# A change to a kernel

A Trainium2 kernel in Tile. Each change is traced through the code before it is run; then its result is given, and at the end why.

## The inputs

From the reference program:

~~~python
D_MODEL = 1024
BATCH = 1
SEQ = 512
DEPTH = 2
DEC_BATCH = 1
DEC_SEQ = 256
PAST_LEN = 128
N_MIXERS = 2
N_FOURIER_LAYERS = (DEPTH + 1) // 2
N_GDN_LAYERS = DEPTH // 2
FNET_GROUP_DIM = 128
FNET_GROUPS = D_MODEL // FNET_GROUP_DIM
GDN_HEAD_DIM = 128
GDN_HEADS = D_MODEL // GDN_HEAD_DIM
GDN_QK_DIM = GDN_HEADS * GDN_HEAD_DIM
GDN_V_DIM = GDN_HEADS * GDN_HEAD_DIM
GDN_QKV_DIM = 2 * GDN_QK_DIM + GDN_V_DIM
GDN_PROJ_DIM = GDN_QKV_DIM + GDN_V_DIM + 4 * GDN_HEADS
CONV_K = 5
CHUNK = 64
FFN_DIM = ((8 * D_MODEL + 3 * 256 - 1) // (3 * 256)) * 256
EPS = 1e-6
kernel_name = 'hybrid_fnet_gdn_adaln_encoder'
_drawn_inputs = setup_inputs
def setup_inputs(seed: int = 0) -> dict:
    key = jax.random.key(seed)
    ks = jax.random.split(key, 24)
    D = D_MODEL
    def nrm(k, shape, scale):
        return jax.random.normal(k, shape, jnp.float32) * scale
    dt = jnp.exp(jax.random.uniform(ks[13], (N_GDN_LAYERS, 2, GDN_HEADS), jnp.float32,
                                    minval=math.log(1e-3), maxval=math.log(1e-1)))
    return {
        'x_prompt': nrm(ks[0], (BATCH, SEQ, D), 1.0),
        'x_sample': nrm(ks[1], (DEC_BATCH, DEC_SEQ, D), 1.0),
        'c_prompt': nrm(ks[2], (BATCH, D), 1.0),
        'c_sample': nrm(ks[3], (DEC_BATCH, D), 1.0),
        'ada_w': nrm(ks[4], (DEPTH, D, 6 * D), 0.5 * D ** -0.5),
        'ada_b': nrm(ks[5], (DEPTH, 6 * D), 0.02),
        'norm_mix_g': 1.0 + nrm(ks[6], (DEPTH, D), 0.02),
        'norm_ffn_g': 1.0 + nrm(ks[7], (DEPTH, D), 0.02),
        'fnet_w': nrm(ks[8], (N_FOURIER_LAYERS, D, D), D ** -0.5),
        'fnet_b': nrm(ks[9], (N_FOURIER_LAYERS, D), 0.02),
        'gdn_w_in': nrm(ks[10], (N_GDN_LAYERS, D, GDN_PROJ_DIM), D ** -0.5),
        'gdn_conv_w': nrm(ks[11], (N_GDN_LAYERS, CONV_K, GDN_QKV_DIM), CONV_K ** -0.5),
        'gdn_a_log': jnp.log(jax.random.uniform(ks[12], (N_GDN_LAYERS, 2, GDN_HEADS), jnp.float32,
                                                minval=1.0, maxval=16.0)),
        'gdn_dt_bias': dt + jnp.log(-jnp.expm1(-dt)),
        'gdn_norm_g': 1.0 + nrm(ks[14], (N_GDN_LAYERS, GDN_HEAD_DIM), 0.02),
        'gdn_w_out': nrm(ks[15], (N_GDN_LAYERS, GDN_V_DIM, D), GDN_V_DIM ** -0.5),
        'ffn_w_gu': nrm(ks[16], (DEPTH, D, 2 * FFN_DIM), D ** -0.5),
        'ffn_w_down': nrm(ks[17], (DEPTH, FFN_DIM, D), FFN_DIM ** -0.5),
        'final_ada_w': nrm(ks[18], (D, 2 * D), 0.5 * D ** -0.5),
        'final_ada_b': nrm(ks[19], (2 * D,), 0.02),
        'final_norm_g': 1.0 + nrm(ks[20], (D,), 0.02),
    }
def setup_inputs(seed=0):
    import zlib
    import numpy as np
    out = dict(_drawn_inputs(seed))
    spreads = {}
    factors = {'norm_mix_g': 7.861,
     'norm_ffn_g': 7.021,
     'fnet_b': 8.0,
     'gdn_norm_g': 25.971,
     'final_norm_g': 9.345,
     'final_ada_b': 2.966}
    for name, (base, spread) in spreads.items():
        noise = np.random.default_rng([zlib.crc32(name.encode()), seed]).standard_normal(out[name].shape)
        drawn = base * np.exp(spread * noise) if base else spread * noise
        out[name] = __import__('jax').numpy.asarray(drawn.astype(out[name].dtype))
    for name, factor in factors.items():
        out[name] = (out[name] * factor).astype(out[name].dtype)
    return out
~~~

## The kernel

This version passes the check below. Parts that the changes do not touch are left out, as marked.

~~~python
import heapq
import math
from contextlib import ExitStack
from functools import partial
import numpy as np
import concourse.bass as bass
import concourse.tile as tile
from concourse import mybir
from concourse._compat import with_exitstack
F32 = mybir.dt.float32
F32R = mybir.dt.float32r
AF = mybir.ActivationFunctionType
ALU = mybir.AluOpType
AX = mybir.AxisListType
PSUM = bass.MemoryType.PSUM
DRAM = bass.MemoryType.DRAM
P = 128
D = 1024
KC = D // P
S0, S1 = 512, 256
T = S0 + S1
NT = T // P
SEGS = ((0, S0), (S0, S1))
FFN = 2816
HC = FFN // P
H = 8
EPS = 1e-6
PARTS = (((0, 4), (4, 4), (8, 4), (12, 4), (16, 4), (20, 2)), ((0, 2), (2, 4), (6, 4), (10, 4), (14, 4), (18, 4)))
HT = T // 2
HK = KC // 2
NEV0, NEV1 = S0 // 4 + 1, S1 // 4 + 1
BASE = 16
WS = 2
XC = (0, 0, 0, 0, 0, 0)
R2G = (3,)
GROUPS = ((S0, T), (0, 2 * P), (2 * P, S0))
YW = 512
PAIRS = (1, 3, 5)
ST = 4
SGB = 3
M7 = 2
WP = 5
LEVELS = (16, 32, 64)
UN = (P + 1) * P
LANES = NT * P // BASE
LSTEP = BASE * (P + 1)
NEGBIG = -1e30
HOPS = (1150.0, 1300.0, 1500.0, 1400.0, 1300.0, 2080.0, 1150.0, 2700.0)
PLACES = (16100.0, 20200.0, 22900.0, 29400.0, 36200.0)
SCAN = 34100.0
_TAB = {}
def _tables():
    cols = {}
    parts = []
    def add(name, a):
        cols[name] = (sum(p.shape[1] for p in parts), a.shape[1])
        parts.append(a.astype(np.float32))
    i = np.arange(P)
    ph = 2 * np.pi * ((i[:, None] * i[None, :]) % P) / P
    add("cosd", np.cos(ph))
    add("sind", np.sin(ph))
    for g, s in ((0, S0), (1, S1)):
        sc = 1.0 / math.sqrt(s * P)
        for kt in range(s // 2 // P):
            t = kt * P + i
            for par in (0, 1):
                cs = np.arange(par, s // 2 + 1, 2)
                ss = np.arange(par if par else 2, s // 2, 2)
                a = 2 * np.pi * ((t[:, None] * cs[None, :]) % s) / s
                b = 2 * np.pi * ((t[:, None] * ss[None, :]) % s) / s
                add(f"seq{g}_{kt}_{par}", np.concatenate([np.cos(a) * sc, np.sin(b) * sc], 1))
    fcols = sum(p.shape[1] for p in parts)
    tri = np.triu(np.ones((P, P)))
    add("tri", tri)
    add("trl", tri.T)
    for b in LEVELS:
        add(f"L{b}", 1.0 * (((i[:, None] // (2 * b)) == (i[None, :] // (2 * b))) & ((i[:, None] // b) != (i[None, :] // b)))
            * (-1.0 if b == LEVELS[-1] else 1.0))
    for b in LEVELS:
        even = ((i // b) % 2 == 0)[:, None]
        add(f"A{b}", np.where(even, tri, tri.T).T)
        add(f"B{b}", np.where(even, tri.T, tri))
    e16 = np.zeros((P, BASE * BASE))
    e16[:] = np.eye(BASE).reshape(1, -1)
    add("eye16", e16)
    tab = np.concatenate(parts, 1)
    _TAB.update(cols=cols, fcols=fcols, tab=np.ascontiguousarray(tab), n=tab.shape[1])
_tables()
COLS = _TAB["cols"]
FCOLS = _TAB["fcols"]
GCOLS = _TAB["n"] - FCOLS
@with_exitstack
def encoder_kernel(
    ctx, tc, x_prompt, x_sample, c_prompt, c_sample, ada_w, ada_b, norm_mix_g, norm_ffn_g, fnet_w, fnet_b,
    gdn_w_in, gdn_conv_w, gdn_a_log, gdn_dt_bias, gdn_norm_g, gdn_w_out, ffn_w_gu, ffn_w_down,
    final_ada_w, final_ada_b, final_norm_g, ident_d, tab_d, y_prompt, y_sample,
):
    nc = tc.nc
    V, A_, G = nc.vector, nc.scalar, nc.gpsimd
    const = ctx.enter_context(tc.tile_pool(name="const", reuse_waits="tile", bufs=1))
    hpool = ctx.enter_context(tc.tile_pool(name="hpool", reuse_waits="tile", bufs=1))
    dram = ctx.enter_context(tc.tile_pool(name="dram", reuse_waits="tile", bufs=1, space=DRAM))
    ident = const.tile([P, P], F32, name="ident")
    nc.sync.dma_start(ident, ident_d)
    ones = const.tile([P, P], F32, name="ones")
    V.memset(ones, 1.0)
    eps = const.tile([P, 1], F32, name="eps")
    V.memset(eps, EPS)
    epsq = const.tile([P, 1], F32, name="epsq")
    V.memset(epsq, P * EPS * EPS)
    def mm(out, lhsT, rhs, start=True, stop=True, **kw):
        return nc.tensor.matmul(out, lhsT, rhs, start=start, stop=stop, **kw)
    def ln_exp_tables(after):
        with tc.issue_after(after.ins):
            return nc.scalar.preload_act_table_set("natural_log_exp_and_others")
    weights = {}
    def weight_pools(stack, order, stg, parts):
        for name in order.split():
            bufs = stg if name == "stg" else parts
            weights[name] = stack.enter_context(tc.tile_pool(name="w" + name, reuse_waits="tile", bufs=bufs, side="right"))
    def split_w(src, into=None):
        n = src.shape[1]
        wh, wl = into or (weights[name].tile([P, HK, P], F32R, name=name) for name in ("wh", "wl"))
        with tc.high_priority():
            A_.copy(wh[:, :n], src)
            V.tensor_tensor(wl[:, :n], src, wh[:, :n].bitcast(F32), ALU.subtract)
        return wh, wl
    def fetch(w2d, k0, kc, m0):
        stg = weights["stg"].tile([P, KC, P], F32, name="stg")
        if m0 is None:
            nc.sync.dma_start(stg[:, :kc, :], w2d[k0 * P : (k0 + 1) * P, : kc * P].rearrange("p (k n) -> p k n", n=P))
        else:
            nc.sync.dma_start(stg[:, :kc, :], w2d[k0 * P : (k0 + kc) * P, m0 : m0 + P].rearrange("(k p) n -> p k n", p=P))
        return stg
    def load_block(w2d, k0, kc, m0):
        stg = fetch(w2d, k0, kc, m0)
        ah, al = [], []
        step = kc if kc <= HK else (kc + 1) // 2
        for a in range(0, kc, step):
            n = min(step, kc - a)
            wh, wl = split_w(stg[:, a : a + n])
            ah += [wh[:, k] for k in range(n)]
            al += [wl[:, k] for k in range(n)]
        return ah, al
    def bank(pool, g=None):
        if pool.name == "ppr1":
            return pool.tile([P, SEGS[g][1]], F32, name=f"pr{g}", bufs=2 - g)
        return pool.tile([P, 512], F32, name="pr")
    def passes(ps, w, ah, al, first=True, **kw):
        kc = len(ah)
        for k in range(kc):
            for n, (a, b) in enumerate(((w[0], ah), (w[0], al), (w[1], ah))):
                last = mm(ps, a[k], b[k], start=(first and k == 0 and n == 0), stop=(k == kc - 1 and n == 2), **kw)
            yield last
    def product(pool, w, ah, al, kc, tick=None):
        out = []
        for g, (lo, ln) in enumerate(SEGS):
            ps = bank(pool, g)[:, :ln]
            for last in passes(ps, w, [a[:, lo : lo + ln] for a in ah[:kc]], [a[:, lo : lo + ln] for a in al[:kc]]):
                if tick:
                    tick(ln * 3 * 0.421, last)
            out.append(ps)
        return out
    def split_to(ah, al, src, eng=None):
        A_.copy(ah, src)
        (eng or V).tensor_tensor(al, src, ah.bitcast(F32), ALU.subtract)
    hh = [hpool.tile([P, T], F32R, name=f"hh{c}") for c in range(KC)]
    hl = [hpool.tile([P, T], F32R, name=f"hl{c}") for c in range(KC)]
    modT = const.tile([P, 14, KC, 2], F32, name="modT")
    biasT = const.tile([P, 14 * KC], F32, name="biasT")
    gT = const.tile([P, 50], F32, name="gT")
    cwT = const.tile([P, 120], F32, name="cwT")
    csT = const.tile([P, KC, 32], F32, name="csT")
    amod = const.tile([P, 5, KC, 2], F32, name="amod")
    def load_rows(wk):
        c16 = wk.tile([16, P], F32, name="c16")
# ... lines 177 to 179 left out
        rows = wk.tile([P, P], F32, name="rows")
        nc.scalar.dma_start(rows[0:96, :], ada_b.rearrange("l (s p) -> (l s) p", p=P))
        nc.scalar.dma_start(rows[96:112, :], final_ada_b.rearrange("(s p) -> s p", p=P))
        rows2 = wk.tile([P, P], F32, name="rows2")
# ... lines 184 to 188 left out
        rows3 = wk.tile([P, P], F32, name="rows3")
        nc.scalar.dma_start(rows3[0:120, :], gdn_conv_w.rearrange("l d (s p) -> (l d s) p", p=P))
        return ld, c16, rows, rows2, rows3
    def setup_c(ps_sm, c16):
        V.memset(csT, 0.0)
        pt = ps_sm.tile([P, 512], F32, name="sm")
        nc.tensor.transpose(pt[:, 0:16], c16, ident[:16, :16])
        V.tensor_copy(csT[:, :, 0:2], pt[:, 0:16].rearrange("p (g k) -> p k g", g=2))
    def setup_rows(ps_sm, rows, rows2, rows3):
        pt = ps_sm.tile([P, 512], F32, name="sm")
        nc.tensor.transpose(pt[:, 16 : 16 + 112], rows[:112, :], ident[:112, :112])
        nc.tensor.transpose(pt[:, 128 : 128 + 49], rows2[:49, :], ident[:49, :49])
        nc.tensor.transpose(pt[:, 256 : 256 + 120], rows3[:120, :], ident[:120, :120])
        V.tensor_copy(biasT, pt[:, 16 : 16 + 112])
        V.tensor_copy(gT[:, :49], pt[:, 128 : 128 + 49])
        V.tensor_copy(cwT, pt[:, 256 : 256 + 120])
    def ada_steps(s, ps_sm, apool):
        w2d, c0 = (ada_w[s // 6], (s % 6) * D) if s < 12 else (final_ada_w, (s - 12) * D)
        ps = ps_sm.tile([P, 512], F32, name="sm")
        for k in range(KC):
            if apool:
                at = apool.tile([P, D], F32, name="at")
            else:
                at = weights["stg"].tile([P, KC, P], F32, name="stg").rearrange("p k n -> p (k n)")
# ... lines 213 to 217 left out
        av = weights["av"].tile([P, 256], F32, name="av")
        V.tensor_copy(av, ps[:, 0:256])
        yield
        pt = ps_sm.tile([P, 512], F32, name="sm")
# ... lines 222 to 230 left out
    def ada(*args):
        for s in args[0]:
            yield from ada_steps(s, *args[1:])
    def advance(gen, n=1000):
        for _ in range(n):
            if next(gen, gen) is gen:
                break
    SH, SC = (0, 3, 6, 9, 12), (1, 4, 7, 10, 13)
    GATE = (2, 5, 8, 11)
    GOFF = (0, 16, 8, 24, 32)
    def make_amod(n):
        V.scalar_tensor_tensor(amod[:, n], modT[:, SC[n]], 1.0,
                               gT[:, GOFF[n] : GOFF[n] + KC].unsqueeze(2).to_broadcast([P, KC, 2]), ALU.add, ALU.mult)
    def rms_scale(xs, psp, sqs, load, pairs=False):
# ... lines 245 to 257 left out
        for g, (lo, ln) in enumerate(SEGS):
# ... lines 259 to 265 left out
    def modulated(n, c, x, rs, t):
        for g, (lo, ln) in enumerate(SEGS):
            V.scalar_tensor_tensor(t[:, lo : lo + ln], x[:, lo : lo + ln], amod[:, n, c, g : g + 1], rs[:, lo : lo + ln],
                                   ALU.mult, ALU.mult)
        return t
    def norm_h(n, xs, psp, wk, load=True):
        make_amod(n)
        rs = rms_scale(xs, psp, lambda: wk.tile([P, T], F32, name="sq", bufs=4), load)
        for c in range(KC):
            t = modulated(n, c, xs[c], rs, wk.tile([P, T], F32, name="nt", bufs=2))
            for g, (lo, ln) in enumerate(SEGS):
                sh = modT[:, SH[n], c, g : g + 1]
                A_.activation(hh[c][:, lo : lo + ln], t[:, lo : lo + ln], AF.Identity, bias=sh)
                V.scalar_tensor_tensor(hl[c][:, lo : lo + ln], t[:, lo : lo + ln], sh, hh[c][:, lo : lo + ln].bitcast(F32),
                                       ALU.add, ALU.subtract)
    def norm_blocks(n, xs, psp, wk, ext, early, load=True, pairs=False):
        def scratch():
            return wk.tile([P, T], F32R, name="g").bitcast(F32)
        make_amod(n)
        rs = rms_scale(xs, psp, scratch, load, pairs)
        eh = hh + [ext.tile([P, T], F32R, name=f"eh{i}") for i in range(6)]
        el = hl + [ext.tile([P, T], F32R, name=f"el{i}") for i in range(6)]
        lo, hi = slice(0, HT), slice(HT, T)
# ... lines 289 to 318 left out
        def half(o, s):
            return [e[:, s] for e in eh[o : o + HK]], [e[:, s] for e in el[o : o + HK]]
        b11 = tuple([e[12 + c // 2][:, (c % 2) * HT : (c % 2 + 1) * HT] for c in range(HK)] for e in (eh, el))
        return {1: b11, 2: half(0, lo), 3: half(0, hi), 5: half(4, lo), 6: half(4, hi), 7: half(8, lo), 4: half(8, hi)}, first
    def gate_up(wgu, ms, blocks, psp, wk):
        def comb(eng, out, a, b, op):
            with tc.high_priority():
                eng.tensor_tensor(out, a, b, op)
        def parts(src):
            wh, wl = split_w(src)
            return [wh[:, k] for k in range(HK)], [wl[:, k] for k in range(HK)]
        def left(m):
# ... lines 331 to 334 left out
            s1 = wk.tile([P, HK, P], F32, name="s1", bufs=WS)
# ... lines 336 to 344 left out
        def keep(dst, ps):
            with tc.high_priority():
                A_.copy(dst, ps[:, :HT])
        def run(jobs):
            gens = [passes(ps[:, :HT], w, *blocks[n], first, skip_group_check=True) for n, w, ps, first in jobs]
            for _ in zip(*gens):
                pass
# ... lines 352 to 367 left out
        sg = [wk.tile([P, T], F32, name="sg", bufs=SGB) for _ in ms]
        up = [wk.tile([P, T], F32, name="up", bufs=2) for _ in ms]
        m7 = [wk.tile([P, HT], F32, name="m7", bufs=M7) for _ in ms]
        px, pw, py = ([bank(psp) for _ in ms] for _ in range(3))
        silu = []
        def gate1(i):
            V.tensor_tensor(sg[i][:, :HT], pw[i][:, :HT], sg[i][:, :HT], ALU.add)
            A_.activation(sg[i][:, :HT], sg[i][:, :HT], AF.Silu)
        def gate2(i):
            silu.append(A_.activation(sg[i][:, HT:], px[i][:, :HT], AF.Silu))
            V.tensor_tensor(sg[i], sg[i], up[i], ALU.mult)
        def up2(i):
            keep(up[i][:, HT:], px[i])
            G.tensor_tensor(up[i][:, HT:], m7[i], up[i][:, HT:], ALU.add)
# ... lines 382 to 387 left out
    def gate_up_whole(wgu, m, plain, psp, wk):
        ws = [load_block(wgu, 0, KC, o + m * P) for o in (0, FFN)]
        ps = [[bank(psp)[:, :HT] for _ in range(2)] for _ in ws]
        gens = [passes(p, w, [a[i][0] for a in plain], [a[i][1] for a in plain], skip_group_check=True)
                for w, pair in zip(ws, ps) for i, p in enumerate(pair)]
        for _ in zip(*gens):
            pass
        sg = wk.tile([P, T], F32, name="sg", bufs=SGB)
# ... lines 396 to 399 left out
        return sg
    def residual(x, ps, gate, m):
        for g, (lo, ln) in enumerate(SEGS):
            V.scalar_tensor_tensor(x[:, lo : lo + ln], ps[g], modT[:, gate, m, g : g + 1], x[:, lo : lo + ln],
                                   ALU.mult, ALU.add)
    LO, HI = slice(0, HT), slice(HT, T)
    def right(sgs, gt, first):
        def pair():
            return tuple(gt.tile([P, T], F32R, name="g") for _ in range(2))
# ... lines 409 to 418 left out
    def down4(l, c0, m0, rights, xs, psp, wk):
        w2d = ffn_w_down[l]
        def fetch2(m):
            stg = weights["stg"].tile([P, KC, P], F32, name="stg")
            nc.sync.dma_start(stg.rearrange("p (k m) n -> p k (m n)", m=2),
                              w2d[c0 * P : (c0 + 4) * P, m * P : (m + 2) * P].rearrange("(k p) n -> p k n", p=P))
            return stg.rearrange("p (k m) n -> p k m n", m=2)
        def four(t):
            return t.rearrange("p (k m) n -> p k m n", m=2)
        def comb(eng, out, a, b, op):
            with tc.high_priority():
                eng.tensor_tensor(out, a, b, op)
        def parts(src):
            wh, wl = (four(weights[name].tile([P, HK, P], F32R, name=name)) for name in ("wh", "wl"))
            with tc.high_priority():
                A_.copy(wh, src)
                V.tensor_tensor(wl, src, wh.bitcast(F32), ALU.subtract)
            return wh, wl
        def left():
# ... lines 438 to 441 left out
            s1 = four(wk.tile([P, HK, P], F32, name="s1", bufs=WS))
# ... lines 443 to 452 left out
        pw, py, px = ([bank(psp) for _ in range(2)] for _ in range(3))
        gate = GATE[2 * l + 1]
        def run(n, ps, first, then):
            wh, wl = next(lefts)
            for i in range(2):
                for _ in passes(ps[i][:, :HT], ([wh[:, k, i] for k in range(2)], [wl[:, k, i] for k in range(2)]),
                                [r[n][0] for r in rights], [r[n][1] for r in rights], first, skip_group_check=True):
                    pass
                then(i, ps[i])
        def into(m, ps, a, b, g):
            x = xs[m][:, a:b]
            o = HT if a >= HT else 0
            with tc.high_priority():
                V.scalar_tensor_tensor(x, ps[:, a - o : b - o], modT[:, gate, m, g : g + 1], x, ALU.mult, ALU.add)
        def low(row):
            return lambda i, ps: into(m0 + 2 * row + i, ps, 0, HT, 0)
        def high(row):
            def fn(i, ps):
                into(m0 + 2 * row + i, ps, HT, S0, 0)
                into(m0 + 2 * row + i, ps, S0, T, 1)
            return fn
        def shared(row):
            def fn(i, ps):
                m = m0 + 2 * row + i
                t = wk.tile([P, HT], F32, name="m7", bufs=M7)
                with tc.high_priority():
                    A_.activation(t, ps[:, :HT], AF.Copy, scale=modT[:, gate, m, 0:1])
                G.tensor_tensor(xs[m][:, LO], xs[m][:, LO], t, ALU.add)
            return fn
# ... lines 482 to 488 left out
    def ffn(l, blocks, first, xs, psp, wk, gt, between, last, done):
        def whole(c0, cn, gs):
            gh, gl = zip(*gs)
            for m in range(KC):
                po = product(psp, load_block(ffn_w_down[l], c0, cn, m * P), gh, gl, cn)
                residual(xs[m], po, GATE[2 * l + 1], m)
                if c0 + cn == HC:
                    done(m)
        def half(c0, m0, gs):
            down4(l, c0, m0, gs, xs, psp, wk)
            between()
        def pair():
            return tuple(gt.tile([P, T], F32R, name="g") for _ in range(2))
        pending, held = [], []
# ... lines 503 to 544 left out
    xd = dram.tile([KC, P, T], F32, name="xd")
    with ExitStack() as l0:
        weight_pools(l0, "stg wh wl", ST + 2, WP)
        xpool = l0.enter_context(tc.tile_pool(name="xpool0", reuse_waits="tile", bufs=1))
        xa = xpool.tile([P, KC, T], F32, name="x")
        xs = [xa[:, c] for c in range(KC)]
        psm = l0.enter_context(tc.tile_pool(name="psm0", reuse_waits="tile", bufs=2, space=PSUM))
        weights["av"] = l0.enter_context(tc.tile_pool(name="avp", reuse_waits="tile", bufs=1))
        ap0 = l0.enter_context(ExitStack())
        apool = ap0.enter_context(tc.tile_pool(name="apool", reuse_waits="tile", bufs=3))
        with ExitStack() as fs:
            pbig = fs.enter_context(tc.tile_pool(name="pbig0", reuse_waits="tile", bufs=3, space=PSUM))
            fp = fs.enter_context(tc.tile_pool(name="fp", reuse_waits="tile", bufs=1))
            wk = fs.enter_context(tc.tile_pool(name="fwk", reuse_waits="tile", bufs=2))
            ld, *rows = load_rows(wk)
            pairs = ((0, 2), (1, 3), (4, 5))
            xt = [fp.tile([P, D], F32, name="xt", bufs=8) for j in range(NT)]
            ftab = fp.tile([P, FCOLS], F32, name="ftab")
# ... lines 563 to 567 left out
            even = [fp.tile([P, D], F32, name=f"even{i}") for i in range(3)]
            odd = [fp.tile([P, D], F32, name=f"odd{i}") for i in range(3)]
            for i, (a, b) in enumerate(pairs):
                ss = wk.tile([P, 2], F32, name="ss")
# ... lines 572 to 580 left out
                for j in (a, b):
                    pt = pbig.tile([P, 1024], F32, name="big")
# ... lines 583 to 590 left out
            NC, NS = S0 // 2 + S1 // 2 + 2, S0 // 2 + S1 // 2 - 2
# ... lines 592 to 595 left out
            for c in range(KC):
                pcs.append(fp.tile([P, NC + NS], F32, name="xt", bufs=8))
                ps = pbig.tile([P, 1024], F32, name="big")
# ... lines 599 to 614 left out
            shs = fp.tile([P, KC, 2], F32, name="shs")
# ... lines 616 to 618 left out
            for c in range(KC):
# ... lines 620 to 625 left out
                pf = pbig.tile([P, 1024], F32, name="big")
# ... lines 627 to 630 left out
                cs_ = wk.tile([P, NC + NS], F32, name="cs_")
                A_.copy(cs_[:, NC:], pf[:, 512 : 512 + NS])
                A_.copy(cs_[:, :NC], pf[:, :NC])
                mx = wk.tile([P, T], F32, name="mx")
# ... lines 635 to 644 left out
        with ExitStack() as fs:
            fp = fs.enter_context(tc.tile_pool(name="fp2", reuse_waits="tile", bufs=1))
            ppr = fs.enter_context(tc.tile_pool(name="ppr0", reuse_waits="tile", bufs=6, space=PSUM))
            advance(ada((2,), psm, apool))
            steps = ada((4, 3), psm, apool)
            gb = fp.tile([P, KC, 2], F32, name="gb")
# ... lines 651 to 658 left out
        with ExitStack() as fs:
            wk = fs.enter_context(tc.tile_pool(name="wk0", reuse_waits="tile", bufs=1))
            gt = fs.enter_context(tc.tile_pool(name="gt0", reuse_waits="tile", bufs=14))
            ex = fs.enter_context(ExitStack())
            ext = ex.enter_context(tc.tile_pool(name="ext0", reuse_waits="tile", bufs=1))
            ppr = fs.enter_context(tc.tile_pool(name="ppr0b", reuse_waits="tile", bufs=6, space=PSUM))
# ... lines 665 to 671 left out
            nk = ex.enter_context(tc.tile_pool(name="nk0", reuse_waits="tile", bufs=1))
            norm_h(2, xs, ppr, nk)
    ogd = dram.tile([H, P, T], F32, name="ogd")
    ga = ctx.enter_context(tc.tile_pool(name="ga", reuse_waits="tile", bufs=1))
    gcd = dram.tile([H, 2 * NT * P], F32, name="gcd")
    with ExitStack() as gs:
        gp = gs.enter_context(tc.tile_pool(name="gp", reuse_waits="tile", bufs=1))
        weight_pools(gs, "wh stg wl", 2, 4)
        dgp = gs.enter_context(tc.tile_pool(name="dgp", reuse_waits="tile", bufs=2, space=DRAM))
        psm = gs.enter_context(tc.tile_pool(name="psm1", reuse_waits="tile", bufs=3, space=PSUM))
        pax = gs.enter_context(tc.tile_pool(name="pax1", reuse_waits="tile", bufs=2, space=PSUM))
        ppr = gs.enter_context(tc.tile_pool(name="ppr1", reuse_waits="tile", bufs=1, space=PSUM))
        win = gdn_w_in[0]
        gtab = gp.tile([P, GCOLS], F32, name="gtab")
        nc.sync.dma_start(gtab, tab_d[:, FCOLS:])
        def mask(name, n=1):
            o, w = COLS[name]
            o -= FCOLS
            m = gtab[:, o : o + w]
            return m if n == 1 else m.unsqueeze(1).to_broadcast([P, n, w])
        def work(name="wa", bufs=2):
            return ga.tile([P, T + 2], F32, name=name, bufs=bufs)
        pad_shape, head_shape = [P, T + 6], [P, T]
        al = gp.tile([P, 16], F32, name="al")
        nc.sync.dma_start(al, gdn_a_log[0].rearrange("a h -> (a h)").partition_broadcast(P))
        dtb = gp.tile([P, 16], F32, name="dtb")
# ... lines 698 to 702 left out
        for _ in zip(*(passes(p, v, [a[:, lo : lo + ln] for a in hh], [a[:, lo : lo + ln] for a in hl], skip_group_check=True)
                       for p, v, (lo, ln) in ((pab[0], w, SEGS[0]), (pk0[0], wk0, SEGS[0]), (pab[1], w, SEGS[1])))):
            pass
        abT = work()
        for g, (lo, ln) in enumerate(SEGS):
            A_.copy(abT[:, lo : lo + ln], pab[g])
        abk = gp.tile([P, NT, 32], F32, name="uu")
        for j in range(NT):
            pt = psm.tile([P, 512], F32, name="sm")
# ... lines 712 to 714 left out
        lg = gp.tile([P, NT, 32], F32, name="rl")
# ... lines 716 to 718 left out
        gg = gp.tile([P, NT, 16], F32, name="tmp")
        V.scalar_tensor_tensor(gg, abk[:, :, 0:16], 0.0, lg[:, :, 0:16], ALU.max, ALU.add)
        V.scalar_tensor_tensor(gg, gg, -1.0, al.unsqueeze(1).to_broadcast([P, NT, 16]), ALU.mult, ALU.mult)
        ngml = gp.tile([P, NT, 16], F32, name="ngml")
        V.scalar_tensor_tensor(ngml, abk[:, :, 16:32], 0.0, lg[:, :, 16:32], ALU.min, ALU.subtract)
        gc = gp.tile([P, NT, 16], F32, name="gc")
        pt = psm.tile([P, 512], F32, name="sm")
# ... lines 726 to 730 left out
        gch = gp.tile([P, H, 2, NT], F32, name="gch")
# ... lines 732 to 734 left out
        tot = gp.tile([P, NT, 16], F32, name="tot")
        V.tensor_copy(tot, pt[:, 96:192].rearrange("p (t h) -> p t h", h=16))
        kds = gp.tile([P, NT, 16], F32, name="kds")
# ... lines 738 to 740 left out
        neg = gp.tile([P, NT, 16], F32, name="neg")
        A_.activation(neg, gc, AF.Exp)
        V.tensor_scalar(neg, neg, -1.0, None, ALU.mult)
        pt = psm.tile([P, 512], F32, name="sm")
        nc.tensor.transpose(pt[:96, :P], gch.rearrange("p h d t -> p (h d t)"), ident)
        gcr = gp.tile([P, 4, P], F32, name="xx")[:96, 0]
        V.tensor_copy(gcr, pt[:96, :P])
        nc.sync.dma_start(gcd.rearrange("h (r i) -> (h r) i", i=P), gcr)
        def fetch_gc(h):
            raw = gp.tile([P, 2, NT, P], F32, name="raw")
            nc.sync.dma_start(raw.rearrange("p d t i -> p (d t i)"), gcd[h].partition_broadcast(P))
            return raw
        raws = [fetch_gc(0)]
        def dram_full(t):
            return bass.AP(t.tensor, t.offset, [[P, P], [UN, NT], [1, P]])
        def dram_lanes(t):
            return bass.AP(t.tensor, t.offset, [[LSTEP, LANES], [P, BASE], [1, BASE]])
        solved = [dgp.tile([NT * UN], F32, name=f"solved{i}", bufs=1) for i in range(2)]
# ... lines 759 to 764 left out
        def silu_factor(e, src):
            V.tensor_scalar(e, src, -44.0, None, ALU.max)
            A_.activation(e, e, AF.Exp, scale=-1.0)
            A_.activation(e, e, AF.Ln, bias=1.0)
            A_.activation(e, e, AF.Exp, scale=-1.0)
        line = {"now": 0.0, "n": 0, "due": []}
        scanned = set()
        def at_time(t, fn):
            line["n"] += 1
            heapq.heappush(line["due"], (t, line["n"], fn))
        def run_next():
            t, _, fn = heapq.heappop(line["due"])
            with tc.issue_after(line["ins"]):
                fn()
        def tick(ns, ins):
            line["ins"] = ins.ins
            line["now"] += ns
            while line["due"] and line["due"][0][0] <= line["now"]:
                run_next()
        def drain():
            while line["due"]:
                line["now"] = max(line["now"], line["due"][0][0])
                run_next()
        def run(gen):
            def step():
                wait = next(gen, None)
                if wait is not None:
                    at_time(line["now"] + wait, step)
            return step
        pad = ga.tile(pad_shape, F32, name="pad")
# ... lines 795 to 797 left out
        def conv_block(h, which, pool, tag, bufs):
# ... lines 799 to 819 left out
            out = pool.tile(head_shape, F32, name=tag, bufs=bufs)
# ... lines 821 to 823 left out
        def feat_norm(src, sq, rs):
            A_.activation(sq, src, AF.Square)
            for lo, ln in SEGS:
                ps = pax.tile([P, 512], F32, name="ax")
                mm(ps[:, :ln], ones, sq[:, lo : lo + ln])
                A_.activation(rs[:, lo : lo + ln], ps[:, :ln], AF.Ln, bias=eps)
            A_.activation(rs, rs, AF.Exp, scale=-0.5)
            return rs
        def tiles6(ap):
            return ap.rearrange("p (t i) -> p t i", i=P)
        NB = 3
        def pairwise(lhs, rhs, done, transpose=False):
            for b0 in range(0, NT, NB):
                pt = pax.tile([P, 512], F32, name="ax")
                for i in range(NB):
                    sl = slice((b0 + i) * P, (b0 + i + 1) * P)
                    o = pt[:, i * P : (i + 1) * P]
                    if transpose:
                        nc.tensor.transpose(o, lhs[:, sl], ident)
                    else:
                        mm(o, lhs[:, sl], rhs[:, sl])
                done(b0, tiles6(pt[:, : NB * P]))
        def token_major(src, name):
            out = gp.tile([P, NT, P], F32, name=name, bufs=2)
            pairwise(src, None, lambda b0, ps: A_.copy(out[:, b0 : b0 + NB], ps), transpose=True)
            return out
        def both(ap, n=NT):
            return ap.unsqueeze(1).to_broadcast([P, 2, n, P])
        def prepare(h):
            def col(t, d, j):
                return t[:, j, d * 8 + h : d * 8 + h + 1]
            raw = raws[h]
            base = line["now"]
            kT = conv_block(h, 1, gp, "kT", 2)
            qd = gp.tile([P, 2, NT, P], F32, name="qd", bufs=2)
            A_.activation(qd, raw, AF.Exp)
            pm = gp.tile([P, 2, NT, P], F32, name="pm", bufs=2)
            for d in range(2):
                G.affine_select(pm[:, d], raw[:, d], pattern=[[0, NT], [1 - 2 * d, P]], compare_op=ALU.is_ge, fill=NEGBIG,
                                base=0, channel_multiplier=2 * d - 1)
                for j in range(NT):
                    A_.activation(pm[:, d, j], pm[:, d, j], AF.Exp, bias=col(ngml, d, j))
            at = gp.tile([P, NT, P], F32, name="at", bufs=2)
            V.tensor_tensor(at, pm[:, 0], pm[:, 1], ALU.add)
            out = {"pm": pm, "qd": qd, "at": at, "kT": kT}
            def norm_k():
                rs = feat_norm(kT, work()[:, :T], work("we")[:, :T])
                V.tensor_tensor(kT, kT, rs, ALU.mult)
            def chunk_kk():
                pairwise(kT, kT, lambda b0, ps: V.tensor_tensor(at[:, b0 : b0 + NB], ps, at[:, b0 : b0 + NB], ALU.mult))
                atd = dgp.tile([NT * UN], F32, name="atd")
                nc.sync.dma_start(dram_full(atd), at)
                out["cc"] = solve(h, atd)
                siblings(out, LEVELS[0])
                out["kk"] = token_major(kT, "kk")
            def decay_q():
                V.tensor_tensor(qd, qd, both(tiles6(qT)), ALU.mult)
            def chunk_kq():
                pairwise(kT, qT, lambda b0, ps: V.tensor_tensor(pm[:, :, b0 : b0 + NB], both(ps, NB), pm[:, :, b0 : b0 + NB], ALU.mult))
            def values():
                out["vk"] = token_major(vT, "vk")
            for t, fn in zip(PLACES, (norm_k, chunk_kk, decay_q, chunk_kq, values)):
                at_time(base + t, fn)
            at_time(base + SCAN, run(scan(h, out)))
            qT = conv_block(h, 0, ga, "qT", 2)
            out["qT"] = qT
            if h < H - 1:
                raws.append(fetch_gc(h + 1))
            vT = conv_block(h, 2, ga, "vT", 1)
            wb = load_block(win, 0, KC, 3 * D + h * P)
            pz = product(ppr, wb, hh, hl, KC, tick)
            e = work("we")[:, :T]
            zs = gp.tile([P, T], F32, name="zs", bufs=2)
            with tc.high_priority():
                for g, (lo, ln) in enumerate(SEGS):
                    A_.copy(zs[:, lo : lo + ln], pz[g])
            silu_factor(e, zs)
            V.tensor_tensor(zs, e, zs, ALU.mult)
            out["zs"] = zs
        def solve(h, atd):
            se = V
            uu = gp.tile([LANES, 2, BASE * BASE], F32, name="uu")
            nc.sync.dma_start(uu[:, 0].rearrange("p (a b) -> p a b", b=BASE), dram_lanes(atd))
            V.tensor_copy(uu[:, 1], uu[:, 0][:, ::-1])
            u4 = uu.rearrange("p d (a b) -> p d a b", b=BASE)
            rl = gp.tile([LANES, 2, BASE * BASE], F32, name="rl")
            V.tensor_copy(rl, eye16.unsqueeze(1).to_broadcast([LANES, 2, BASE * BASE]))
            r4 = rl.rearrange("p d (a b) -> p d a b", b=BASE)
            tmp = gp.tile([LANES, BASE * BASE // 2], F32, name="tmp")
# ... lines 913 to 919 left out
            V.tensor_tensor(uu[:, 0], uu[:, 0], eye16, ALU.subtract)
            nc.sync.dma_start(dram_lanes(solved[h % 2]), uu[:, 0].rearrange("p (a b) -> p a b", b=BASE))
            cc = gp.tile([P, NT, P], F32, name="cc", bufs=2)
            nc.sync.dma_start(cc, dram_full(solved[h % 2]))
            return cc
        def siblings(src, lv):
            src["am"] = gp.tile([P, NT, P], F32, name="am")
            G.tensor_tensor(src["am"], src["at"], mask(f"L{lv}", NT), ALU.mult)
        def invert(src):
            cc = src["cc"]
            rr = gp.tile([P, 2, NT, P], F32, name="rr")
            halves = range(0, NT, NB)
            for lv in LEVELS:
                am = src["am"]
                r2 = gp.tile([P, NT, P], F32, name="r2")
                for b0 in halves:
                    (G if b0 in R2G else V).tensor_tensor(r2[:, b0 : b0 + NB], cc[:, b0 : b0 + NB], mask(f"B{lv}", NB), ALU.mult)
                if lv != LEVELS[0]:
                    yield HOPS[0]
                t1 = {}
                for b0 in halves:
                    pt = psm.tile([P, 512], F32, name="sm")
                    for i in range(NB):
                        nc.tensor.transpose(pt[:, i * P : (i + 1) * P], cc[:, b0 + i], ident)
                    t1[b0] = gp.tile([P, NB, P], F32, name="t1", bufs=3)
                    V.tensor_tensor(t1[b0], tiles6(pt[:, : NB * P]), mask(f"A{lv}", NB), ALU.mult)
                if lv == LEVELS[-1]:
                    for d in range(2):
                        G.affine_select(rr[:, d], cc, pattern=[[0, NT], [1 - 2 * d, P]], compare_op=ALU.is_ge, fill=0.0,
                                        base=0, channel_multiplier=2 * d - 1)
                yield HOPS[1]
                zz = {}
                for b0 in halves:
                    pt = psm.tile([P, 512], F32, name="sm")
                    for i in range(NB):
                        mm(pt[:, i * P : (i + 1) * P], am[:, b0 + i], t1[b0][:, i])
                    zz[b0] = gp.tile([P, NB, P], F32, name="t1", bufs=3)
                    A_.copy(zz[b0], tiles6(pt[:, : NB * P]))
                if lv != LEVELS[-1]:
                    siblings(src, 2 * lv)
                yield HOPS[2]
                for b0 in halves:
                    cm = cc[:, b0 : b0 + NB]
                    pt = psm.tile([P, 512], F32, name="sm")
                    for i in range(NB):
                        mm(pt[:, i * P : (i + 1) * P], zz[b0][:, i], r2[:, b0 + i])
                    if lv != LEVELS[-1]:
                        V.tensor_tensor(cm, cm, tiles6(pt[:, : NB * P]), ALU.subtract)
                    else:
                        hp = P // 2
                        A_.copy(rr[:hp, 0, b0 : b0 + NB, hp:], tiles6(pt[:hp, : NB * P])[:, :, hp:])
                        A_.copy(rr[hp:, 1, b0 : b0 + NB, :hp], tiles6(pt[hp:, : NB * P])[:, :, :hp])
            return rr
        def scan(h, src):
            pm, qd, kT, kk = src["pm"], src["qd"], src["kT"], src["kk"]
            def col(t, d, j):
                return t[:, j, d * 8 + h : d * 8 + h + 1]
            rr = yield from invert(src)
            vk, zs = src["vk"], src["zs"]
            st = gp.tile([P, 2 * NT - 4, P], F32, name="st")
            yy = gp.tile([P, 2 * NT, P], F32, name="yy")
            orders = ((0, (0, 1, 2, 3)), (1, (3, 2, 1, 0)), (0, (4, 5)), (1, (5, 4)))
            slot, total = {}, 0
            for stp in range(4):
                live = [(d, od[stp]) for d, od in orders if stp < len(od)]
                more = sum(stp + 1 < len(od) for _, od in orders)
                first, total = total, total + len(live)
                slot.update({dj: first + i for i, dj in enumerate(live)})
                def group(lhs, rhs, n):
                    ps = psm.tile([P, 512], F32, name="sm")
                    for i in range(n):
                        mm(ps[:, i * P : (i + 1) * P], lhs(*live[i]), rhs(i))
                    return tiles6(ps[:, : n * P])
                if stp:
                    yield HOPS[3]
                    pk = group(lambda d, j: kT[:, j * P : (j + 1) * P], lambda i: st[:, first - 4 + i], len(live))
                    xx = gp.tile([P, 4, P], F32, name="xx")
                    for i, (d, j) in enumerate(live):
# ... lines 998 to 1001 left out
                yield HOPS[4]
                py = group(lambda d, j: rr[:, d, j], xin, len(live))
                yk = gp.tile([P, 4, P], F32, name="yk") if more else None
                for i, (d, j) in enumerate(live[:more]):
                    A_.activation(yk[:, i], py[:, i], AF.Copy, scale=col(kds, d, j))
                A_.copy(yy[:, first:total], py)
                if more:
                    yield HOPS[5]
                    pu = group(lambda d, j: kk[:, j], lambda i: yk[:, i], more)
                    if stp == 0:
                        A_.copy(st[:, :more], pu)
                    else:
                        for i, (d, j) in enumerate(live[:more]):
                            V.scalar_tensor_tensor(st[:, total - 4 + i], st[:, first - 4 + i], col(tot, d, j), pu[:, i], ALU.mult, ALU.add)
            yield HOPS[6]
            firsts = {(d, od[0]) for d, od in orders}
            ob = gp.tile([P, T], F32, name="ob")
            for b0 in range(0, NT, NB):
                po = psm.tile([P, 512], F32, name="sm")
                for j in range(b0, b0 + NB):
                    ops = []
                    for d in range(2):
                        if (d, j) not in firsts:
                            ops.append((st[:, slot[d, j] - 4], qd[:, d, j]))
                        ops.append((yy[:, slot[d, j]], pm[:, d, j]))
                    for i, (a, b) in enumerate(ops):
                        mm(po[:, (j - b0) * P : (j - b0 + 1) * P], a, b, start=(i == 0), stop=(i == len(ops) - 1))
                A_.copy(ob[:, b0 * P : (b0 + NB) * P], po[:, : NB * P])
            flat = "p t i -> p (t i)"
            sq = gp.tile([P, 2 * NT, P], F32, name="yy")
            so, sq = sq[:, :NT].rearrange(flat), sq[:, NT:].rearrange(flat)
            A_.activation(sq, src["qT"], AF.Square, scale=P * math.sqrt(EPS))
            A_.activation(so, ob, AF.Square)
            G.tensor_tensor(so, so, sq, ALU.add)
            yield HOPS[7]
            rs = gp.tile([P, 2, NT, P], F32, name="rr")[:, 0].rearrange(flat)
            for lo, ln in SEGS:
                ps = psm.tile([P, 512], F32, name="sm")
# ... lines 1040 to 1044 left out
            if h < H - 1:
                nc.sync.dma_start(ogd[h], zs)
            else:
                split_to(hh[h], hl[h], zs)
            scanned.add(h)
        for h in range(H):
            prepare(h)
        while H - 2 not in scanned:
            run_next()
        for h in range(H - 1):
            ob = work()[:, :T]
            nc.sync.dma_start(ob, ogd[h])
            split_to(hh[h], hl[h], ob)
        xs = [ga.tile(pad_shape, F32, name="pad"), *(ga.tile(head_shape, F32, name=n, bufs=b) for n, b in (("qT", 2), ("vT", 1))),
              work("we"), work("we"), work(), work()]
        xs = [x[:, :T] for x in xs]
        for m in range(KC - 1):
            nc.sync.dma_start(xs[m], xd[m])
            po = product(ppr, load_block(gdn_w_out[0], 0, H - 1, m * P), hh, hl, H - 1, tick)
            residual(xs[m], po, GATE[2], m)
        drain()
    with ExitStack() as l1:
        weight_pools(l1, "stg wh wl", ST, WP)
        xs.append(ga.tile([P, T], F32, name="qT", bufs=2))
        w7 = load_block(gdn_w_out[0], 0, H, (KC - 1) * P)
        nc.sync.dma_start(xs[-1], xd[KC - 1])
        ppr = l1.enter_context(tc.tile_pool(name="ppr2", reuse_waits="tile", bufs=8, space=PSUM))
        wk = l1.enter_context(tc.tile_pool(name="wk1", reuse_waits="tile", bufs=1))
        gt = l1.enter_context(tc.tile_pool(name="gt1", reuse_waits="tile", bufs=14))
        eps_ = l1.enter_context(ExitStack())
        ext = eps_.enter_context(tc.tile_pool(name="ext1", reuse_waits="tile", bufs=1))
        po = product(ppr, w7, hh, hl, H)
        residual(xs[-1], po, GATE[2], KC - 1)
        wh, wl = load_block(gdn_w_out[0], H - 1, KC - 1, None)
        for m in range(KC - 1):
            po = product(ppr, (wh[m : m + 1], wl[m : m + 1]), hh[H - 1 :], hl[H - 1 :], 1)
            residual(xs[m], po, GATE[2], m)
        blocks, first = norm_blocks(3, xs, ppr, gt, ext, lambda plain: gate_up_whole(ffn_w_gu[1], 0, plain, ppr, wk), False, True)
        make_amod(4)
        def finish(c0, gh, gl, silu):
            eps_.close()
            fk = l1.enter_context(tc.tile_pool(name="fk", reuse_waits="tile", bufs=1))
            ld = ln_exp_tables(silu)
            cn = len(gh)
            wide = [h[:, : HK * P].rearrange("p (k n) -> p k n", n=P) for h in hh[HK:] + hh[:HK]]
            widel = [h[:, : HK * P].rearrange("p (k n) -> p k n", n=P) for h in hl[HK:] + hl[:HK]]
            shb = fk.tile([P, 2, D], F32, name="shb")
            dg = fk.tile([P, 2, KC, P], F32, name="dg")
            for g in range(2):
                for u in range(2):
                    pt = bank(ppr)
                    for m in range(4):
                        mm(pt[:, m * P : (m + 1) * P], modT[:, SH[4], 4 * u + m, g : g + 1].to_broadcast([P, P]), ident)
# ... lines 1098 to 1100 left out
            rs = fk.tile([P, NT], F32, name="rsf")
            def turn(x, a, out, m):
                n = x.shape[1]
                pt = bank(ppr)[:, :n]
                for j in range(0, n, P):
                    mm(pt[:, j : j + P], x[:, j : j + P], a)
                (A_.copy if m % 2 else V.tensor_copy)(out, pt.rearrange("p (j i) -> p j i", i=P))
            def scale(y, acc, sq, g, j0, nj):
                ps = bank(ppr)
                for j in range(nj):
                    for i, a in enumerate((acc, sq)):
# ... lines 1112 to 1116 left out
                for u in range(0, D, YW):
                    for j in range(nj):
# ... lines 1119 to 1124 left out
                        row = (j0 + j) * P - g * S0
                        nc.sync.dma_start((y_sample if g else y_prompt)[0, row : row + P, u : u + YW], v)
            w, later = [], []
            for n, (lo, hi) in enumerate(GROUPS):
                g, j0, nj = int(lo >= S0), lo // P, (hi - lo) // P
                y = fk.tile([P, 2, D], F32, name="y", bufs=3)
                acc = fk.tile([P, 2 * P], F32, name="acc", bufs=2)[:, : hi - lo]
                for m in range(KC):
                    if n == 0:
                        stg = fetch(ffn_w_down[1], c0, cn, m * P)
                        w.append(split_w(stg[:, :cn], (wide[m], widel[m])))
                    wh, wl = w[m]
                    po = bank(ppr)[:, : hi - lo]
                    for _ in passes(po, ([wh[:, k] for k in range(cn)], [wl[:, k] for k in range(cn)]),
                                    [a[:, lo:hi] for a in gh], [a[:, lo:hi] for a in gl]):
# ... lines 1140 to 1142 left out
                    sq = acc if m == 0 else fk.tile([P, 2 * P], F32, name="sqf", bufs=2)[:, : hi - lo]
# ... lines 1144 to 1154 left out
_INS = ['x_prompt', 'x_sample', 'c_prompt', 'c_sample', 'ada_w', 'ada_b', 'norm_mix_g', 'norm_ffn_g', 'fnet_w', 'fnet_b',
        'gdn_w_in', 'gdn_conv_w', 'gdn_a_log', 'gdn_dt_bias', 'gdn_norm_g', 'gdn_w_out', 'ffn_w_gu', 'ffn_w_down',
        'final_ada_w', 'final_ada_b', 'final_norm_g']
_OUTS = [((1, S0, D), 'float32'), ((1, S1, D), 'float32')]
def kernel(**inputs):
# ... lines 1160 to 1165 left out
    for name, a in host:
        arrays[f"in_{name}_dram"] = a
        args.append(nc.dram_tensor(f"in_{name}_dram", a.shape, mybir.dt.from_np(a.dtype), kind="ExternalInput").ap())
    for i, (shape, dtype) in enumerate(_OUTS):
        args.append(nc.dram_tensor(f"out_{i}_dram", shape, mybir.dt.from_np(np.dtype(dtype)), kind="ExternalOutput").ap())
# ... lines 1171 to 1175 left out
~~~

## The check

Each version is built for the chip and then run in the instruction-level simulator with its race detector on. The run must end, and the outputs must be finite and agree with the reference within bounds. A version can fail by a data race, a semaphore race, a deadlock, NaN or inf, wrong values, a read of memory that it has not written, or a refusal by the build. The simulator fills memory that was never written with NaN and refuses most reads of bytes that still belong to an earlier tile. Tile gives a tile its slot at its first write; tiles of one tag take their slots in the order in which the code first writes them, while other ready work may be reordered; a deadlock over slots is found when the kernel is built. The race detector takes semaphore waits and drains, with what follows from them, as order. Queue order serves between TensorE's matmuls and transposes, except in the row-tile case below; on another engine it does not order a compute instruction's write after an earlier compute instruction's read, whatever the distance. It also counts as data races, when nothing orders them, two engines on one PSUM bank and 32-partition quadrant, reads included; two matmuls from different row tiles of one tiling mode into one bank and quadrant; and two Pool instructions in which different Q7 cores both read or both write the same 16 partitions, the cores being counted from each operand's start partition. A wait on an engine's compute instruction covers its earlier compute instructions. Most reads of SBUF or PSUM bytes last written under another tensor's name are refused, padding included.

## Change 1, to the kernel above

~~~diff
--- before.py
+++ after.py
@@ -45,9 +45,9 @@
 LANES = NT * P // BASE
 LSTEP = BASE * (P + 1)
 NEGBIG = -1e30
-HOPS = (1150.0, 1300.0, 1500.0, 1400.0, 1300.0, 2080.0, 1150.0, 2700.0)
+HOPS = (1950.0, 1300.0, 1500.0, 1400.0, 1300.0, 2080.0, 1150.0, 4500.0, 1900.0)
 PLACES = (16100.0, 20200.0, 22900.0, 29400.0, 36200.0)
-SCAN = 34100.0
+SCAN = 35000.0
 _TAB = {}
 def _tables():
     cols = {}
@@ -927,7 +927,6 @@
             G.tensor_tensor(src["am"], src["at"], mask(f"L{lv}", NT), ALU.mult)
         def invert(src):
             cc = src["cc"]
-            rr = gp.tile([P, 2, NT, P], F32, name="rr")
             halves = range(0, NT, NB)
             for lv in LEVELS:
                 am = src["am"]
@@ -944,6 +943,7 @@
                     t1[b0] = gp.tile([P, NB, P], F32, name="t1", bufs=3)
                     V.tensor_tensor(t1[b0], tiles6(pt[:, : NB * P]), mask(f"A{lv}", NB), ALU.mult)
                 if lv == LEVELS[-1]:
+                    rr = gp.tile([P, 2, NT, P], F32, name="rr")
                     for d in range(2):
                         G.affine_select(rr[:, d], cc, pattern=[[0, NT], [1 - 2 * d, P]], compare_op=ALU.is_ge, fill=0.0,
                                         base=0, channel_multiplier=2 * d - 1)
@@ -999,7 +999,7 @@
                     xin = lambda i: xx[:, i]
                 else:
                     xin = lambda i: vk[:, live[i][1]]
-                yield HOPS[4]
+                yield HOPS[4 if stp else 8]
                 py = group(lambda d, j: rr[:, d, j], xin, len(live))
                 yk = gp.tile([P, 4, P], F32, name="yk") if more else None
                 for i, (d, j) in enumerate(live[:more]):
@@ -1049,17 +1049,38 @@
             scanned.add(h)
         for h in range(H):
             prepare(h)
-        while H - 2 not in scanned:
-            run_next()
-        for h in range(H - 1):
+        def gated(h):
             ob = work()[:, :T]
             nc.sync.dma_start(ob, ogd[h])
             split_to(hh[h], hl[h], ob)
+        w01 = [load_block(gdn_w_out[0], 0, H - 1, m * P) for m in range(2)]
+        for h in range(H - 2):
+            gated(h)
         xs = [ga.tile(pad_shape, F32, name="pad"), *(ga.tile(head_shape, F32, name=n, bufs=b) for n, b in (("qT", 2), ("vT", 1))),
               work("we"), work("we"), work(), work()]
         xs = [x[:, :T] for x in xs]
         for m in range(KC - 1):
             nc.sync.dma_start(xs[m], xd[m])
+        jobs = [(bank(ppr, g), w01[m], *SEGS[g]) for m, g in ((0, 0), (0, 1), (1, 0))]
+        ready = [passes(ps, w, [a[:, lo : lo + ln] for a in hh[: H - 1]], [a[:, lo : lo + ln] for a in hl[: H - 1]],
+                        skip_group_check=True) for ps, w, lo, ln in jobs]
+        def onward():
+            for (_, _, _, ln), gen in zip(jobs, ready):
+                tick(ln * 3 * 0.421, next(gen))
+        for h in range(H - 2):
+            onward()
+        while H - 2 not in scanned:
+            line["now"] = max(line["now"], line["due"][0][0])
+            run_next()
+        gated(H - 2)
+        onward()
+        residual(xs[0], [jobs[0][0], jobs[1][0]], GATE[2], 0)
+        lo, ln = SEGS[1]
+        ps = bank(ppr, 1)
+        for last in passes(ps, w01[1], [a[:, lo : lo + ln] for a in hh[: H - 1]], [a[:, lo : lo + ln] for a in hl[: H - 1]]):
+            tick(ln * 3 * 0.421, last)
+        residual(xs[1], [jobs[2][0], ps], GATE[2], 1)
+        for m in range(2, KC - 1):
             po = product(ppr, load_block(gdn_w_out[0], 0, H - 1, m * P), hh, hl, H - 1, tick)
             residual(xs[m], po, GATE[2], m)
         drain()
~~~

### Trace

1. Diff in order.
 - `HOPS` gains a ninth entry and longer waits, and `SCAN` becomes 35000. Only the trace order of scan steps shifts.
 - `rr` (pool `gp`, tag `rr`, one slot) moves from the start of `invert` to the last level.
 - `yield HOPS[4 if stp else 8]` alters a wait.
 - The tail gets `gated(h)`, which uses `work()` (tag `wa`, two slots), `ogd`, `hh` and `hl`. `w01` takes tags `stg`, `wh` and `wl`.
 - `gated` runs for 0..5, then `xs` and its seven DMAs follow, then `jobs` on banks `pr0`, `pr1`, `pr0`. `onward` runs six times.
 - The loop on `scanned` follows, then `gated(H - 2)`, a seventh `onward`, residual 0, one more `pr1` bank, residual 1, and the old loop from m = 2.

2. `HOPS` and `SCAN`: do one-slot tags of successive heads cross? One head takes four products, each 768 * 3 * 0.421 * 8 = 7760 ns, so bases lie 31040 apart.
 - A scan's waits are: levels 2800 + 4750 + 4750 = 12300, first step 1900, then 3 * 1300, 3 * 1400, 3 * 2080, 1150 and 4500. The sum is 34190, so scan h ends at base + 69190.
 - Scan h+1 starts at base + 66040, so the two now overlap by about 3 us.
 - In the overlap, scan h has left only its final part after `HOPS[7]`, which allocates `rs` under tag `rr`.

3. `rr` moved: is that order sound? Head h's `rs` is traced at base + 69190. Head h+1 allocates `rr` at 66040 + 2800 + 4750 + 1950 = base + 75540, after `rs`.
 - At the old place the new `rr` would have been traced at 66040, before `rs`.
 - `rr` is a Python local set in the last trip of `for lv in LEVELS` and used after it at `A_.copy(rr[:hp, 0, ...` and `return rr`, both after the assignment. Both `affine_select` calls write all of `rr` before any read. The move holds.

4. Other tags in the overlap.
 - `yy`: the tile `sq` under that tag is traced at base + 64690, and head h+1's `yy` comes after its `invert`, at 66040 + 12300 + 1900. Order kept.
 - `am`: its last level-64 read for head h is at 35000 + 2800 + 4750 + 1950 + 1300 = base + 45800, and `siblings` of head h+1 comes at 31040 + 20200 = base + 51240. Order kept.
 - `pm` and `qd` have two slots. Head h reads them until base + 64690, and head h+2 starts at base + 62080 with a convolution product first. Part of `conv_block` and of `scan` is left out, so nothing more is claimed there.

5. `w01`: `load_block` with kc = 7 cuts as step 4, so two `wh` and two `wl` tiles per block. Two blocks hold all four slots of each. The m = 2 block needs the slots of `w01[0]`, which the jobs 0 and 1 matmuls free without needing m = 2. This closes on `weight_pools(gs, "wh stg wl", 2, 4)`.

6. `jobs` banks: `bufs=2 - g` gives `pr0` two slots and `pr1` one. Jobs take `pr0`, `pr1`, `pr0`, one bank each. The later `bank(ppr, 1)` waits for `residual(xs[0], ...)`, which is traced before it and needs nothing from it. The three interleaved groups lie in three different banks, so `first_mm` in one does not clear another's bits; the Trainium skill's PSUM page limits the clearing to the bank holding the output.

7. `onward` trips: each generator yields once per k of seven. Trips 0 to 5 read `hh[0..5]`; the seventh reads `hh[6]` and comes after `gated(H - 2)`. No `next` runs past the end. For row 0, `gated(5)` reads `ogd[5]`, whose scan ends at base7 - 62080 + 69190 = base7 + 7110, before `prepare(7)` finishes at base7 + 31040. So the write to `ogd` is traced before the read.

8. `xs` before scan 6 ends: `xs[1]` takes the `qT` slot of head 6 and `xs[2]` the single `vT` slot. Scan 6 still reads `qT`, and `values` of head 7 (base7 + 36200) reads `vT`; both are traced after the `xs` DMAs. Does that close a ring? Those readers depend on `gp` tiles and `psm` or `pax` banks, not on any `xs` tile, so the DMAs merely come later. No ring here.

9. Tag `wa`: run its tiles in order. `work()` gives `bufs=2`. `gated(0..5)` make six short-lived `ob` tiles, each released after its `split_to`. The list then ends with `work("we"), work("we"), work(), work()`, so `xs[5]` and `xs[6]` are the seventh and eighth `wa` tiles. Both are written by `nc.sync.dma_start(xs[m], xd[m])` for m in 0..6, and now occupy both slots.

10. Next comes `gated(H - 2)`: `ob = work()[:, :T]`, the ninth `wa` tile. Its first write is `nc.sync.dma_start(ob, ogd[h])`, which needs a slot, so `xs[5]` or `xs[6]` must be released.
 - Could the scheduler give this `ob` a slot first? Tiles of one tag are first written in code order, and the two `xs` DMAs come before it in the code. So no.
 - Could `xs[5]` be released early? Its accessors include `residual(xs[m], po, GATE[2], m)` for m = 5, and later `norm_blocks(3, xs, ...)`. A release depends on all of them.

11. Does the m = 5 residual need `ob`? It reads `po` from `product(ppr, ..., hh, hl, H - 1, tick)`, whose k = 6 matmul reads `hh[6]` and `hl[6]`. Those are written by `split_to(hh[h], hl[h], ob)` with h = 6, from this same `ob`.
 - The ring is: `ob` DMA waits for the release of `xs[5]`; that release waits for residual 5; residual 5 waits for the matmul on `hh[6]`; that waits for the split of `ob`.
 - `xs[6]` gives the same ring through m = 6.
 - The removed block had every `gated`-like load, 0..6, ahead of the `xs` list, so no `ob` waited for a slot that `xs[5]` or `xs[6]` held.

12. Weighing: steps 2 to 8 close. Step 11 is a ring in slot allocation that no schedule avoids, since two long-lived tiles hold both slots of `wa` while a third is needed to feed their own readers. It is met when the kernel is built, before any simulated instruction could race or produce a value. The forecast is a deadlock over slots.

Verdict before the run: it deadlocks (chance of passing: 3 in 100).

### Result

The version deadlocked.

~~~text
DeadlockException: Deadlock detected!
Tile pr1_12509 (needed by I-12510, InstMatmult from kernel.py::112) is waiting for a slot of tag 'pr1' (without tag= or offset=, a tile's tag is its name) of pool 'ppr1' (bufs=1); all of that tag's slots are held by pr1_12263.
Tile stg_12718 (needed by I-12719, InstDMACopy from kernel.py::133) is waiting for a slot of tag 'stg' (without tag= or offset=, a tile's tag is its name) of pool 'wstg' (bufs=2); all of that tag's slots are held by stg_12559, stg_12642.
Tile wh_12565 (needed by I-12567, InstTensorCopy from kernel.py::125) is waiting for a slot of tag 'wh' (without tag= or offset=, a tile's tag is its name) of pool 'wwh' (bufs=4); all of that tag's slots are held by wh_12210, wh_12216, wh_12220, wh_12561.
Tile pr0_12569 (needed by I-12570, InstMatmult from kernel.py::112) is waiting for a slot of tag 'pr0' (without tag= or offset=, a tile's tag is its name) of pool 'ppr1' (bufs=2); all of that tag's slots are held by pr0_12262, pr0_12264.
Tile qT_12966 (needed by I-12977, InstDMACopy from kernel.py::1091) is waiting for a slot of tag 'qT' (without tag= or offset=, a tile's tag is its name) of pool 'ga' (bufs=2); all of that tag's slots are held by qT_11884, qT_12249.
Tile wa_12479 (needed by I-12480, InstDMACopy from kernel.py::1054) is waiting for a slot of tag 'wa' (without tag= or offset=, a tile's tag is its name) of pool 'ga' (bufs=2); all of that tag's slots are held by wa_12253, wa_12254.
If the tiles on a line above must be live at the same time, raise bufs= for their tag or give some of them another tag.
  line 1192, in kernel: with tile.TileContext(nc) as tc:
~~~

## Trying a fix

Steps 9 to 11 of the trace found this fault. In the message, wa_12479 is the `ob` of `gated(H - 2)`, written at kernel.py::1054, and wa_12253 and wa_12254 are `xs[5]` and `xs[6]`. The first write of `xs[6]` has to follow that `ob`.

~~~diff
--- before.py
+++ after.py
@@ -1060,5 +1060,5 @@
               work("we"), work("we"), work(), work()]
         xs = [x[:, :T] for x in xs]
-        for m in range(KC - 1):
+        for m in range(KC - 2):
             nc.sync.dma_start(xs[m], xd[m])
         jobs = [(bank(ppr, g), w01[m], *SEGS[g]) for m, g in ((0, 0), (0, 1), (1, 0))]
@@ -1074,4 +1074,5 @@
             run_next()
         gated(H - 2)
+        nc.sync.dma_start(xs[KC - 2], xd[KC - 2])
         onward()
         residual(xs[0], [jobs[0][0], jobs[1][0]], GATE[2], 0)
~~~

A slot is given at the first write, so `wa` now serves `xs[5]`, the last `ob`, then `xs[6]`. That `ob` is released by its split, which needs no `xs` tile, and residual 6 still follows the load of `xs[6]`. The other lines of the message look like followers of the ring. A second fault could still sit in the longer overlap of scans, whose left-out lines cannot be checked, but the printed tags keep their order. Chance of passing: 88 in 100.

The patched version passed the check.

The run confirms the cure: the build finds a slot order and the check passes, in the simulator and not on a chip. The patch adds no order beyond what two slots force. It gives up the early load of `xs[6]`, which now follows the load of `ogd[6]`; the other six `xs` loads stay early, and every other line of the change stays. The printed code shows no second place where tag `wa` runs short.

## Why change 1 failed

The rule is the slot order of one tag: tiles of a tag are first written in code order, as stated with the check, and a slot comes back only after the last use of the tile in it. The code supplies the ring. In the kernel before the change, all seven `ob` loads preceded the `xs` list, so no `ob` waited for a slot that an `xs` tile held.

On a chip. The build stops while the instructions are being ordered, so no program exists and nothing reaches a chip.

The trace in hindsight. Steps 9 to 11 decided it, and they hold. Step 2's end time and overlap are false, though its sum of waits, 34190, is right. `run` counts each wait from `line["now"]`, which `tick` moves by 647 or 323 ns at a time in the printed `product`, so a wait that comes due during a product is rounded up to a tick. If all four products of a head tick as the printed `product` does, scan h ends near base + 76950 and not 69190, the overlap is about 10 us and not 3, and it begins while scan h is still in its third chunk step. The times in steps 3 and 4 are too low for the same reason; `rs` still precedes the next `rr`, near base + 78250. Step 7's base7 + 7110 rests on the same end time; it becomes about base7 + 14870, still before `prepare(7)` finishes. By the same count head h reads `pm` and `qd` until near base + 72430, while the first product of head h+2 ends near base + 69840. If that product comes before its `qd`, as step 4 takes it, the new `qd` can be traced before those last reads, so the try's sentence that the printed tags keep their order does not hold for these two. Such a write waits for the slot, and the pass shows that no ring comes of it. Step 3's contrast with the old place changes no slot, because a tile gets its slot at its first write and that `affine_select` did not move. Steps 2 to 4 and 8 rested in part on left-out lines of `conv_block` and `scan`. The patched version has the same `HOPS`, `SCAN` and `rr` placement, so the closings of steps 3 and 4 stand in the check. It also keeps the early loads of `xs[1]` and `xs[2]` into `qT` and `vT`, so step 8's finding of no ring there stands as well.

To carry over. When a load is moved behind the first writes of long-lived tiles of its own tag, count that tag's slots in code order and check whether the holders' release depends on the data the late tile brings.
